# A change to a kernel

A Trainium2 kernel in Tile for eight cores. Each change is traced through the code before it is run; then its result is given, and at the end why.

## The inputs

From the reference program:

~~~python
D_MODEL = 1024
BATCH = 1
SEQ = 1024
DEPTH = 1
SSD_EXPAND = 2
SSD_INNER = SSD_EXPAND * D_MODEL
SSD_HEAD_DIM = 64
SSD_HEADS = SSD_INNER // SSD_HEAD_DIM
SSD_GROUPS = 4
SSD_HEADS_PER_GROUP = SSD_HEADS // SSD_GROUPS
SSD_STATE = 128
SSD_CONV = 4
SSD_CHUNK = 128
SSD_CONV_DIM = SSD_INNER + 2 * SSD_GROUPS * SSD_STATE
POOL_WINDOWS = (2, 4, 8, 16)
POOL_GROUPS = len(POOL_WINDOWS)
POOL_WIDTH = D_MODEL
POOL_GROUP_DIM = POOL_WIDTH // POOL_GROUPS
FFN_HIDDEN = 2816
FFN_CONV = 3
N_BRANCHES = 2
N_MOD = 6
EPS = 1e-6
IN_WIDTH = SSD_INNER + SSD_CONV_DIM + SSD_HEADS + POOL_WIDTH + N_BRANCHES * D_MODEL
kernel_name = "hybrid_ssd_pool_convglu_adaln_block"
_first_inputs = setup_float32
_narrow_inputs = setup_float32
~~~

The reference program's inputs, by name, type and shape, before any split over the cores:

~~~text
x: bfloat16 [1, 1024, 1024]
c: bfloat16 [1, 1024]
w_ada: bfloat16 [1, 1024, 6144]
b_ada: bfloat16 [1, 6144]
g_norm1: bfloat16 [1, 1024]
w_in: bfloat16 [1, 1024, 8224]
ssd_conv_w: bfloat16 [1, 4, 3072]
ssd_conv_b: bfloat16 [1, 3072]
ssd_dt_bias: bfloat16 [1, 32]
ssd_a_log: bfloat16 [1, 32]
ssd_d: bfloat16 [1, 32]
g_ssd_norm: bfloat16 [1, 2048]
w_ssd_out: bfloat16 [1, 2048, 1024]
w_pool_grp: bfloat16 [1, 4, 256, 256]
pool_scale: bfloat16 [1, 1024]
w_pool_out: bfloat16 [1, 1024, 1024]
w_out: bfloat16 [1, 1024, 1024]
g_norm2: bfloat16 [1, 1024]
w_ffn_in: bfloat16 [1, 1024, 5632]
ffn_conv_w: bfloat16 [1, 3, 2816]
ffn_conv_b: bfloat16 [1, 2816]
w_ffn_out: bfloat16 [1, 2816, 1024]
g_final: bfloat16 [1024]
~~~

## The kernel

This version passes the check below. Parts that the changes do not touch are left out, as marked.

~~~python
from contextlib import ExitStack
import numpy as np
import ml_dtypes
import concourse.bass as bass
import concourse.tile as tile
from concourse.libnrt import ArmIdentity, get_dma_mask_from_physical
from concourse import mybir
BF = mybir.dt.bfloat16
F32 = mybir.dt.float32
ALU = mybir.AluOpType
ACTF = mybir.ActivationFunctionType
GROUPS = [list(range(8))]
EPS = 1e-6
NW = 31
def input_shard_spec():
    return {}
def _tables():
    i = np.arange(128)
    ident = np.eye(128, dtype=np.float32)
    tri = (i[:, None] <= i[None, :]).astype(np.float32)
    sel = np.zeros((128, 32), np.float32)
    for s in range(3):
        sel[s * 32 + np.arange(32), np.arange(32)] = 1.0
    consts = np.concatenate([ident, tri, sel], axis=1).astype(ml_dtypes.bfloat16)
    band = np.zeros((8, 128, 3, 128), np.float32)
    for r in range(8):
        w = 2 ** (r // 2 + 1)
        d = i[None, :] - i[:, None]
        inw = ((d >= 0) & (d < w)).astype(np.float32)
        cnt = np.minimum(i + 1, w).astype(np.float32)
        band[r, :, 0] = inw / cnt[None, :] - ident
        band[r, :, 1] = inw / w - ident
        dp = d + 128
        band[r, :, 2] = ((dp >= 0) & (dp < w)).astype(np.float32) / w
    return consts, band.reshape(8 * 128, 384).astype(ml_dtypes.bfloat16)
def kernel(tc: tile.TileContext, ins: dict, outs: list) -> None:
    nc = tc.nc
    V, S, T, G, Q = nc.vector, nc.scalar, nc.tensor, nc.gpsimd, nc.sync
# ... lines 39 to 45 left out
    def xchg(dst, src, pattern, repeat):
        with tc.collective(replica_groups=GROUPS, shared_outs=[dst], sems=1) as cc:
            (rs,) = cc.sems
            kw = {"repeat": pattern} if repeat else {"rearrange": pattern}
            inc = cc.remote_dma_broadcast_einops(dst, src, remote_sem=rs, **kw)
            cc.wait_inc(rs, inc, acquire=[dst])
            return cc.last_trigger
    def after(dma, trig):
        tc.add_manual_dep(
            dma.ins,
            trig.ins.name,
            mybir.DependencyInfo(mybir.DependencyClass.Sync, mybir.DependencyReason.DATA),
            reason="behind the exchange on the DMA engines",
        )
    def arms(engines):
        for arm in tc.SwitchCoreId(engines):
            mates = [ArmIdentity(int(arm) // 8 * 8 + j, n=512) for j in range(8)]
            yield arm, arm.logical % 8, {m.logical % 8: m.pa for m in mates}
    def order(later, first):
        tc.add_manual_dep(
            later.ins,
            first.ins.name,
            mybir.DependencyInfo(mybir.DependencyClass.NoSync, mybir.DependencyReason.DATA),
            reason="queue order",
        )
# ... lines 71 to 77 left out
    ):
        es1 = ExitStack()
        c1 = es1.enter_context(tc.sbuf_pool(name="c1", bufs=1))
        t1 = es1.enter_context(tc.sbuf_pool(name="t1", bufs=2))
        def wtile(shape, name, dt=BF):
            return wt.tile(shape, dt, name=name, tag="w")
        def psA(name="psa"):
            return pA.tile([128, 512], F32, name=name, tag="a")
        rot = [0]
        def psR(name):
            i = rot[0] % 7
            rot[0] += 1
            pool, tag = ((pA, "a"), (pB, "b"), (pA, "a"), (pC, "c"), (pA, "a"), (pB, "b"), (pC, "c"))[i]
            return pool.tile([128, 512], F32, name=name, tag=tag)
        wi = ins["w_in"][0].rearrange("(k p) n -> p k n", p=128)
        wada_v = ins["w_ada"][0].rearrange("(p k) n -> p k n", k=8)
        al32 = cs.tile([128, 32], BF, name="al32")
        S.dma_start(out=al32[:], in_=ins["ssd_a_log"][:, :].partition_broadcast(128))
        c_sb = cs.tile([128, 8], BF, name="c_sb")
        S.dma_start(out=c_sb[:], in_=ins["c"][0].rearrange("(p k) -> p k", k=8))
        xt = [wtile([128, 2, 1024], "xt%d" % q) for q in range(4)]
        def load_x(c):
            return Q.dma_start(out=xt[c // 2][:, c % 2, :], in_=ins["x"][0, 128 * c : 128 * c + 128, :])
# ... lines 101 to 104 left out
        bada0 = cs.tile([1, 256], BF, name="bada0")
# ... lines 106 to 108 left out
        consts = cs.tile([128, 288], BF, name="consts")
        G.dma_start(out=consts[:], in_=consts_d[:, :])
        rows0 = cs.tile([8, 128], BF, name="rows0")
        G.dma_start(out=rows0[:], in_=ins["g_norm1"][0].rearrange("(k c) -> k c", c=128))
        rows1 = cs.tile([32, 128], BF, name="rows1")
# ... lines 114 to 118 left out
            in_=cw[:, 0:2048].rearrange("k (r b c) -> k r b c", r=8, c=128)[:, bass.ds(pid, 1), :, :],
        )
        G.dma_start(
            out=rows1[8:12, :],
            in_=cw[:, 2048:3072].rearrange("k (g c) -> k g c", c=128)[:, bass.ds(par * 4 + grp, 1), :],
        )
        G.dma_start(out=rows1[16:18, :], in_=cb[0:2048].rearrange("(r b c) -> r b c", r=8, c=128)[bass.ds(pid, 1), :, :])
        G.dma_start(
            out=rows1[18:19, :], in_=cb[2048:3072].rearrange("(g c) -> g c", c=128)[bass.ds(par * 4 + grp, 1), :]
        )
        a32 = cs.tile([128, 32], F32, name="a32")
        ia = S.activation(a32[:], al32[:], ACTF.Exp)
        sc = cs.tile([128, 8], BF, name="sc")
        order(S.activation(sc[:], c_sb[:], ACTF.Silu), ia)
        ident = consts[:, 0:128]
        tri = cs.tile([128, 128], F32, name="tri")
        V.tensor_copy(tri[:], consts[:, 128:256])
        sel = consts[0:96, 256:288]
        ones_bf = cs.tile([128, 128], BF, name="ones_bf")
        V.memset(ones_bf[:], 1.0)
        tribig = cs.tile([128, 128], BF, name="tribig")
        V.tensor_scalar(out=tribig[:], in0=tri[:], scalar1=-1.0e30, scalar2=1.0e30, op0=ALU.mult, op1=ALU.add)
        ones_f = cs.tile([128, 128], F32, name="ones_f")
        V.memset(ones_f[:], 1.0)
        mhalf = cs.tile([128, 4], F32, name="mhalf")
        V.memset(mhalf[:], -0.5)
        eps_t = cs.tile([128, 1], F32, name="eps_t")
        V.memset(eps_t[:], EPS)
        i_snd = []
        def mod_part(parts, tag):
            ps = psA("mod")
            for j, (w, col, bt, bc_) in enumerate(parts):
                for k in range(8):
                    T.matmul(ps[:, j : j + 1], w[:, k, col : col + 128], sc[:, k : k + 1], start=(k == 0), stop=False)
                T.matmul(ps[:, j : j + 1], bt[0:1, bc_ : bc_ + 128], ones_bf[0:1, 0:1], start=False, stop=True)
            n = len(parts)
            snd = cs.tile([128, n], F32, name="msnd" + tag)
            i_snd.append(V.tensor_copy(snd[:], ps[:, 0:n]))
            rcv = cs.tile([128, 8, n], F32, name="mrcv" + tag)
            return snd, rcv
        msnd0, mrcv0 = mod_part([(wada0, 128 * j, bada0, 128 * j) for j in range(2)], "0")
        trig0 = xchg(mrcv0[:], msnd0[:], "R p f -> S p R f", True)
        mod0 = mrcv0[:].rearrange("p r f -> p (r f)")
        for c in range(4, 8):
# ... lines 163 to 165 left out
        wdt = c1.tile([128, 8, 4], BF, name="wdt")
# ... lines 167 to 170 left out
        band = c1.tile([128, 3, 128], BF, name="band")
# ... lines 172 to 175 left out
        bada1 = cs.tile([1, 512], BF, name="bada1")
# ... lines 177 to 180 left out
        Q.dma_start(out=wgt[:, :, 128:256], in_=wi[:, :, bass.ds(pid * 128 + 7200, 128)])
        Q.dma_start(out=wgt[:, :, 0:128], in_=wi[:, :, bass.ds(pid * 128 + 6176, 128)])
        uT = [wtile([128, 2, 1024], "uT%d" % q) for q in range(4)]
        x_own = cs.tile([128, 1024], BF, name="x_own")
        Q.dma_start(out=x_own[:], in_=ins["x"][0, bass.ds(pid * 128, 128), :])
        pr = psA("rowsT")
        T.matmul(pr[:, 0:8], rows0[:], consts[0:8, 0:8], start=True, stop=True)
        g1c = cs.tile([128, 8], F32, name="g1c")
        i_g1c = V.tensor_copy(g1c[:], pr[:, 0:8])
        i_msnd0 = i_snd[0]
        a1 = cs.tile([128, 8], F32, name="a1")
        V.scalar_tensor_tensor(out=a1[:], in0=mod0[:, 8:16], scalar=1.0, in1=g1c[:], op0=ALU.add, op1=ALU.mult)
        s1 = mod0[:, 0:8]
        def uT_k(k):
            return uT[k // 2][:, k % 2, :]
        ssq = cs.tile([128, 8], F32, name="ssq")
        rs1 = cs.tile([128, 8], F32, name="rs1")
        diag = c1.tile([128, 8, 128], BF, name="diag", tag="diag")
        snd2 = c1.tile([128, 8, 3, 128], BF, name="snd2")
        junk2 = snd2[:].rearrange("p a b l -> p (a b l)")
        def norm_sq(c, eng):
            src = xt[c // 2][:, c % 2, :]
            if eng == "a":
                return S.activation(junk2[:, 0:1024], src, ACTF.Square, accum_out=ssq[:, c : c + 1])
            return V.scalar_tensor_tensor(
                out=junk2[:, 1024:2048], in0=src, scalar=1.0, in1=src, op0=ALU.mult, op1=ALU.mult,
                accum_out=ssq[:, c : c + 1],
            )
        def norm_rs(c0, c1_):
            hs = slice(c0, c1_)
            ve = t1.tile([128, 4], F32, name="ve")
            n = c1_ - c0
            V.tensor_scalar(out=ve[:, 0:n], in0=ssq[:, hs], scalar1=1.0 / 1024, scalar2=EPS, op0=ALU.mult, op1=ALU.add)
            ip = G.tensor_tensor(out=rs1[:, hs], in0=ve[:, 0:n], in1=mhalf[:, 0:n], op=ALU.pow)
            for c in range(c0, c1_):
                idg = V.tensor_scalar(out=diag[:, c, :], in0=ident, scalar1=rs1[:, c : c + 1], scalar2=None, op0=ALU.mult)
            return ip, idg
        def make_uT(half):
            ev = {}
            for k in range(8):
                ps = psR("xT")
                for i in range(4):
                    c = 4 * half + i
                    T.matmul(
                        ps[:, 128 * i : 128 * i + 128],
                        xt[c // 2][:, c % 2, 128 * k : 128 * k + 128],
                        diag[:, c, :],
                        start=True,
                        stop=True,
                    )
                dst = uT_k(k)[:, 512 * half : 512 * half + 512]
                if k % 2 == 0:
                    ev["a"] = S.activation(dst, ps[:], ACTF.Identity, bias=s1[:, k : k + 1], scale=a1[:, k : k + 1])
                else:
                    ev["v"] = V.tensor_scalar(
                        out=dst, in0=ps[:], scalar1=a1[:, k : k + 1], scalar2=s1[:, k : k + 1], op0=ALU.mult, op1=ALU.add
                    )
            return ev
# ... lines 239 to 250 left out
        sd4 = cs.tile([128, 4], BF, name="sd4")
        lates.append(G.dma_start(out=sd4[:], in_=ins["ssd_d"][:, bass.ds(pid * 4, 4)].partition_broadcast(128)))
        db4 = cs.tile([128, 4], BF, name="db4")
        lates.append(G.dma_start(out=db4[:], in_=ins["ssd_dt_bias"][:, bass.ds(pid * 4, 4)].partition_broadcast(128)))
# ... lines 255 to 259 left out
        norm_rs(4, 8)
        pr1 = psA("rowsT1")
        T.matmul(pr1[:, 0:32], rows1[:], consts[0:32, 0:32], start=True, stop=True)
        colT = cs.tile([128, 32], F32, name="colT")
        V.tensor_copy(colT[:], pr1[:, 0:32])
        gcol = cs.tile([128, 2], BF, name="gcol")
        V.tensor_copy(gcol[:], colT[:, 20:22])
        T_last = [None]
        def proj(ps, w, col, half, k0=0, k1=8):
            first = None
            for k in range(k0, k1):
                i = T.matmul(
                    ps[:],
                    w[:, k, col : col + 128],
                    uT_k(k)[:, 512 * half : 512 * half + 512],
                    start=(k == 0),
                    stop=(k == 7),
                )
                first = first or i
            T_last[0] = i
            return first
        post = [c1.tile([128, 1024], BF, name="post%d" % q) for q in range(2)]
        bcp = c1.tile([128, 2, 1024], BF, name="bcp")
        post += [bcp[:, 0, :], bcp[:, 1, :]]
        def tapcol(blk, k):
            i = k * 2 + blk if blk < 2 else 8 + k
            return colT[:, i : i + 1]
# ... lines 287 to 289 left out
        def conv_pair(blks, half):
            o = 512 * half
            accs, raws = [], []
            for blk in blks:
                ps = psR("proj")
                w, col = ((wxs, 128 * blk) if blk < 2 else (wBC, 128 * (blk - 2)))
                prs.append((proj(ps, w, col, half), T_last[0]))
                rw = raw[blk // 2][:, blk % 2, :]
                S.copy(rw[:, o : 512 + o], ps[:])
                acc = t1.tile([128, 512], F32, name="acc")
                G.tensor_scalar(
                    out=acc[:], in0=rw[:, o : 512 + o], scalar1=tapcol(blk, 3), scalar2=colT[:, 16 + blk : 17 + blk], op0=ALU.mult, op1=ALU.add
                )
                accs.append(acc)
                raws.append(rw)
            for k in (2, 1, 0):
                d = 3 - k
                lo = d if half == 0 else 0
                for blk, rw, acc in zip(blks, raws, accs):
                    V.scalar_tensor_tensor(
                        out=acc[:, lo:512],
                        in0=rw[:, o + lo - d : o + 512 - d],
                        scalar=tapcol(blk, k),
                        in1=acc[:, lo:512],
                        op0=ALU.mult,
                        op1=ALU.add,
                    )
            for blk, acc in zip(blks, accs):
                dst = post[blk][:, o : o + 512] if blk < 2 else bcp[:, bass.ds(par, 1), o : o + 512]
                src = acc[:] if blk < 2 else acc[:].unsqueeze(1)
                silus.append(S.activation(dst, src, ACTF.Silu))
        dx = cs.tile([128, 8, 4], F32, name="dx")
        dt = cs.tile([128, 32], F32, name="dt")
        nda = cs.tile([128, 8, 4], F32, name="nda")
        nac = cs.tile([128, 64], F32, name="nac")
        etot = cs.tile([128, 32], F32, name="etot")
        dif = cs.tile([128, 32], F32, name="dif")
        dte = cs.tile([128, 32], F32, name="dte")
        spl = cs.tile([128, 3, 32], BF, name="spl")
        acT = cs.tile([96, 128], BF, name="acT")
        def dt_proj():
            ps = psA("dtp")
            for c in range(8):
                for k in range(8):
# ... lines 334 to 340 left out
            idx = V.tensor_tensor(
                out=dx[:],
                in0=ps[:, 0:32].rearrange("p (c h) -> p c h", h=4),
                in1=db4[:].unsqueeze(1).to_broadcast([128, 8, 4]),
                op=ALU.add,
            )
            na = cs.tile([128, 8, 4], F32, name="na")
            V.scalar_tensor_tensor(out=na[:], in0=dx[:], scalar=-1.0, in1=dx[:], op0=ALU.mult, op1=ALU.min)
            ex = cs.tile([128, 8, 4], F32, name="ex")
            S.activation(ex[:], na[:], ACTF.Exp)
            ln = cs.tile([128, 8, 4], F32, name="ln")
            i_ln.append(S.activation(ln[:], ex[:], ACTF.Ln, bias=1.0))
            return ln, idx
        def dt_rest(ln):
            V.scalar_tensor_tensor(
                out=dt[:].rearrange("p (c h) -> p c h", h=4), in0=dx[:], scalar=0.0, in1=ln[:], op0=ALU.max, op1=ALU.add
            )
            V.tensor_tensor(
                out=nda[:],
                in0=dt[:].rearrange("p (c h) -> p c h", h=4),
                in1=a32[:, bass.ds(V_pid * 4, 4)].unsqueeze(1).to_broadcast([128, 8, 4]),
                op=ALU.mult,
            )
        def dt_acum():
            nda2 = nda[:].rearrange("p c h -> p (c h)")
            ps2 = psA("acp")
            i_acp = T.matmul(ps2[:, 0:32], tri[:], nda2, start=True, stop=True)
            order(i_acp, i_zp[1])
            T.matmul(ps2[:, 32:64], ones_f[:], nda2, start=True, stop=True)
            V.tensor_copy(nac[:], ps2[:, 0:64])
            V.tensor_tensor(out=dif[:], in0=nac[:, 0:32], in1=nac[:, 32:64], op=ALU.subtract)
            V.tensor_copy(spl[:, 0, :], nac[:, 0:32])
            r1 = cs.tile([128, 32], F32, name="r1")
            V.tensor_tensor(out=r1[:], in0=nac[:, 0:32], in1=spl[:, 0, :], op=ALU.subtract)
            V.tensor_copy(spl[:, 1, :], r1[:])
            r2 = cs.tile([128, 32], F32, name="r2")
            V.tensor_tensor(out=r2[:], in0=r1[:], in1=spl[:, 1, :], op=ALU.subtract)
            V.tensor_copy(spl[:, 2, :], r2[:])
        def dt_split():
            ps3 = psA("act")
            T.matmul(ps3[0:96, 0:128], spl[:].rearrange("p a b -> p (a b)"), ident, start=True, stop=True)
            V.tensor_copy(acT[:], ps3[0:96, 0:128])
        V_pid = pid
# ... lines 384 to 387 left out
        i_bcp = silus[-1]
        with tc.collective(replica_groups=GROUPS, shared_outs=[bcp[:]], sems=1, alternate_barrier_sems=True) as cb2:
            for arm, rank, by_rank in arms([mybir.EngineType.Pool]):
                mask = get_dma_mask_from_physical(by_rank[rank].phys, by_rank[rank ^ 1].phys)
                cb2.remote_dma(
                    bcp[:, rank % 2, :],
                    bcp[:, rank % 2, :],
                    remote_sem=cb2.sems[0],
                    pid=by_rank[rank ^ 1].pnc,
                    routing_id=by_rank[rank ^ 1].rid,
                    dma_engine_mask=mask,
                )
                cb2.wait_inc(cb2.sems[0], mask.bit_count(), acquire=[bcp[:]])
        ln, idx = dt_proj()
        dd = c1.tile([128, 2, 128], BF, name="dd")
        dcol = cs.tile([128, 2], F32, name="dcol")
        for b in range(2):
            for h in range(2):
                i = V.tensor_copy(dcol[64 * h : 64 * h + 64, b : b + 1], sd4[64 * h : 64 * h + 64, 2 * b + h : 2 * b + h + 1])
                order(i, idx)
            V.tensor_scalar(out=dd[:, b, :], in0=ident, scalar1=dcol[:, b : b + 1], scalar2=None, op0=ALU.mult)
        dt_rest(ln)
        conv_pair((0, 1), 1)
        i_zp = []
        sz = c1.tile([128, 2, 1024], BF, name="sz")
        def z_block(b, half):
            ps = psR("proj")
            i = proj(ps, wz, 128 * b, half)
            order(i, prs[-1][1])
            i_zp.append(T_last[0])
            o = 512 * half
            silus.append(S.activation(sz[:, b, o : o + 512], ps[:], ACTF.Silu))
            order(silus[-1], i_ln[0])
        snd1 = c1.tile([128, 8, 2, 128], BF, name="snd1")
        rcv1 = cs.tile([128, 8, 2, 128], BF, name="rcv1")
        rcv2 = cs.tile([128, 8, 3, 128], BF, name="rcv2")
        snd3 = c1.tile([128, 8, 128], BF, name="snd3")
        rcv3 = cs.tile([128, 8, 128], BF, name="rcv3")
        st = cs.tile([128, 4, 64], F32, name="st")
        stb = [cs.tile([128, 4, 64], BF, name="stb%d" % q) for q in range(2)]
        def ssd_pre(half):
            o = 512 * half
            p1b = psA("tpB")[:].bitcast(BF)
            BT = t1.tile([128, 4, 128], BF, name="BT")
            for i in range(4):
                T.transpose(p1b[:, 128 * i : 128 * i + 128], post[2][:, o + 128 * i : o + 128 * i + 128], ident)
            S.copy(BT[:].rearrange("p a b -> p (a b)"), p1b[:, 0:512])
            p3 = psA("cb")
            for i in range(4):
                sl = slice(o + 128 * i, o + 128 * i + 128)
                T.matmul(p3[:, 128 * i : 128 * i + 128], post[2][:, sl], post[3][:, sl], start=True, stop=True)
            cbm = t1.tile([128, 4, 128], BF, name="cbm")
            V.tensor_copy(cbm[:].rearrange("p c l -> p (c l)"), p3[:])
            p2b = psA("tpX")[:].bitcast(BF)
            for i in range(4):
                for b in range(2):
                    T.transpose(
                        p2b[:, 256 * i + 128 * b : 256 * i + 128 * b + 128],
                        post[b][:, o + 128 * i : o + 128 * i + 128],
                        ident,
                    )
            xdt = t1.tile([128, 4, 4, 64], BF, name="xdt")
            V.tensor_tensor(
                out=xdt[:].rearrange("p c h q -> p (c h) q"),
                in0=p2b.rearrange("p (c q) -> p c q", q=64),
                in1=dt[:, 16 * half : 16 * half + 16].unsqueeze(2).to_broadcast([128, 16, 64]),
                op=ALU.mult,
            )
            xde = t1.tile([128, 4, 4, 64], BF, name="xde")
            return BT, xdt, xde, cbm
        def ssd_A(c, pre):
# ... lines 459 to 461 left out
            bc = pB.tile([128, 4, 128], F32, name="bc", tag="b")
            for h in range(4):
                T.matmul(
                    bc[:, h, :],
                    sel[:, 4 * c + h : 4 * c + h + 1].to_broadcast([96, 128]),
                    acT[:],
                    start=(h == 0),
                    stop=False,
                    skip_group_check=True,
                )
            Cp = None
            if c > 0:
                E = t1.tile([128, 4, 128], BF, name="E")
                S.activation(E[:], bc[:], ACTF.Exp, scale=-1.0)
                Cp = t1.tile([128, 4, 128], BF, name="Cp")
                G.tensor_tensor(
                    out=Cp[:], in0=E[:], in1=post[3][:, tok].unsqueeze(1).to_broadcast([128, 4, 128]), op=ALU.mult
                )
            i_mask = T.matmul(
                bc[:].rearrange("p h l -> p (h l)"),
                ident,
                tribig[:].unsqueeze(1).to_broadcast([128, 4, 128]),
                start=False,
                stop=True,
                skip_group_check=True,
            )
            dec = t1.tile([128, 4, 128], BF, name="dec")
            for h in range(4):
                i_dec = S.activation(
                    dec[:, h, :], bc[:, h, :], ACTF.Exp, bias=nac[:, 4 * c + h : 4 * c + h + 1], scale=-1.0
                )
                order(i_dec, exps[1])
            G.tensor_tensor(
                out=xde[:, i, :, :],
                in0=xdt[:, i, :, :],
                in1=dte[:, 4 * c : 4 * c + 4].unsqueeze(2).to_broadcast([128, 4, 64]),
                op=ALU.mult,
            )
            return dec, Cp, i_mask
        def ssd_M(c, pre, dec):
            M = t1.tile([128, 4, 128], BF, name="M")
            V.tensor_tensor(
                out=M[:], in0=dec[:], in1=pre[3][:, c % 4, :].unsqueeze(1).to_broadcast([128, 4, 128]), op=ALU.mult
            )
            return M
        def ssd_B(c, pre, M, Cp):
            BT, xdt, xde, cbm = pre
            i = c % 4
            tok = slice(128 * c, 128 * c + 128)
            yb = pC.tile([128, 512], F32, name="yb", tag="c")
            for b in range(2):
                T.matmul(
                    yb[:, 128 * b : 128 * b + 128], dd[:, b, :], post[b][:, tok], start=True, stop=False,
                    skip_group_check=True,
                )
                for hh in range(2):
                    h = 2 * b + hh
                    T.matmul(
                        yb[64 * hh : 64 * hh + 64, 128 * b : 128 * b + 128],
                        xdt[:, i, h, :],
                        M[:, h, :],
                        start=False,
                        stop=(c == 0),
                        skip_group_check=True,
                    )
                    if c > 0:
                        last = T.matmul(
                            yb[64 * hh : 64 * hh + 64, 128 * b : 128 * b + 128],
                            stb[(c - 1) % 2][:, h, :],
                            Cp[:, h, :],
                            start=False,
                            stop=True,
                            skip_group_check=True,
                        )
            if c < 7:
                sp = pD.tile([128, 512], F32, name="sp", tag="d")
                T.matmul(
                    sp[:, 0:256], BT[:, i, :], xde[:, i, :, :].rearrange("p h q -> p (h q)"), start=True, stop=True
                )
                spv = sp[:, 0:256].rearrange("p (h q) -> p h q", q=64)
                if c == 0:
                    V.tensor_copy(st[:], spv)
                else:
                    for h in range(4):
                        V.scalar_tensor_tensor(
                            out=st[:, h, :],
                            in0=st[:, h, :],
                            scalar=etot[:, 4 * c + h : 4 * c + h + 1],
                            in1=spv[:, h, :],
                            op0=ALU.mult,
                            op1=ALU.add,
                        )
                G.tensor_copy(stb[c % 2][:], st[:])
            yz = t1.tile([128, 2, 128], BF, name="yz")
            V.tensor_tensor(
                out=yz[:], in0=yb[:, 0:256].rearrange("p (b l) -> p b l", l=128), in1=sz[:, :, tok], op=ALU.mult
            )
            sq = t1.tile([128, 2, 128], BF, name="sq")
            V.tensor_tensor(out=sq[:], in0=yz[:], in1=yz[:], op=ALU.mult)
            i_s2 = V.tensor_tensor(
                out=snd2[:, c, 0:2, :], in0=yz[:], in1=gcol[:].unsqueeze(2).to_broadcast([128, 2, 128]), op=ALU.mult
            )
            return yb, sq, i_s2
        def ssd_C(c, yb, sq, _):
            for b in range(2):
                last = T.matmul(yb[:, 256:384], ones_bf[:], sq[:, b, :], start=(b == 0), stop=(b == 1))
            S.copy(snd2[:, c, 2, :], yb[:, 256:384])
            return last
        ptok = c1.tile([128, 8, 128], BF, name="ptok", tag="diag")
        def gate_units(q, half, dst, behind=None):
            hold = {}
            def first():
                hold["ps"] = psA("gate")
                i0 = proj(hold["ps"], wgt, 128 * q, half, 0, 4)
                if behind is not None:
                    order(i0, behind)
            def second():
                proj(hold["ps"], wgt, 128 * q, half, 4, 8)
                S.activation(
                    dst[:, 4 * half : 4 * half + 4], hold["ps"][:].rearrange("p (c l) -> p c l", l=128), ACTF.Tanh, scale=0.5
                )
            return [first, second]
        def ptok_units(half):
            hold = {}
            def part(i0):
                if i0 == 0:
                    hold["ps"] = psA("ptok")
                ps = hold["ps"]
                for i in range(i0, i0 + 2):
# ... lines 591 to 599 left out
                if i0 == 2:
                    S.copy(ptok[:, 4 * half : 4 * half + 4, :], ps[:].rearrange("p (c l) -> p c l", l=128))
            return [lambda: part(0), lambda: part(2)]
        def band_unit(half):
            ps = psA("pool")
            for i in range(4):
                c = 4 * half + i
                T.matmul(
                    ps[:, 128 * i : 128 * i + 128], ptok[:, c, :], band[:, 0 if c == 0 else 1, :], start=True, stop=(c == 0)
                )
                if c > 0:
                    T.matmul(ps[:, 128 * i : 128 * i + 128], ptok[:, c - 1, :], band[:, 2, :], start=False, stop=True)
            V.tensor_copy(snd1[:, 4 * half : 4 * half + 4, 1, :], ps[:].rearrange("p (c l) -> p c l", l=128))
        units = ptok_units(0) + ptok_units(1)
# ... lines 614 to 616 left out
        def fill(n):
            for _ in range(n):
                if units:
                    units.pop(0)()
# ... lines 621 to 627 left out
        exps = [
            S.activation(etot[:], nac[:, 32:64], ACTF.Exp, scale=-1.0),
            S.activation(dte[:], dif[:], ACTF.Exp),
        ]
        for e in exps:
            for i in silus:
                order(e, i)
        msnd1, mrcv1 = mod_part([(wada1[j // 2], 128 * (j % 2), bada1, 128 * j) for j in range(4)], "1")
        trig1 = xchg(mrcv1[:], msnd1[:], "R p f -> S p R f", True)
        mod1 = mrcv1[:].rearrange("p r f -> p (r f)")
        esx = ExitStack()
        cx = esx.enter_context(tc.collective(replica_groups=GROUPS, shared_outs=[rcv1[:], rcv2[:], rcv3[:]], sems=3))
        st_A, st_B, i_bc = {}, {}, {}
        for c in range(8):
            dec, Cp, i_bc[c] = ssd_A(c, pre[c // 4])
            if c == 6:
                m16 = cs.tile([128, 32], BF, name="m16")
                i_m16 = V.tensor_copy(m16[:], mod1)
                prm = psA("modT")
                i_mt = T.matmul(prm[0:32, 0:128], m16[:], ident, start=True, stop=True)
                mrow = cs.tile([32, 128], BF, name="mrow")
                V.tensor_scalar(out=mrow[:], in0=prm[0:32, 0:128], scalar1=0.5, scalar2=None, op0=ALU.mult)
                order(i_mt, i_bc[5])
                order(i_m16, st_B[4][2])
            if c == 6:
                units += gate_units(0, 0, snd3, i_bc[6])
            fill(1)
            if c > 0:
                st_B[c - 1] = ssd_B(c - 1, pre[(c - 1) // 4], *st_A[c - 1])
            if c == 1:
                pre.append(ssd_pre(1))
            elif c != 3:
                fill(1)
            M = ssd_M(c, pre[c // 4], dec)
            st_A[c] = (M, Cp)
            if c > 1:
                ssd_C(c - 2, *st_B[c - 2])
        fill(99)
        inc1 = cx.remote_dma_broadcast_einops(rcv1[:], snd1[:], remote_sem=cx.sems[0], rearrange="R p S b l -> S p R b l")
        st_B[7] = ssd_B(7, pre[1], *st_A[7])
        ssd_C(6, *st_B[6])
        last7 = ssd_C(7, *st_B[7])
        inc2 = cx.remote_dma_broadcast_einops(rcv2[:], snd2[:], remote_sem=cx.sems[1], rearrange="R p S b l -> S p R b l")
        gates_d = nc.dram_tensor("gate_rows", [32, 128], BF)
        i_gd = Q.dma_start(out=gates_d[:, :], in_=mrow[:])
        after(i_gd, cx.last_trigger)
        gate1b = cs.tile([128, 1024], BF, name="gate1b")
        gate2b = cs.tile([128, 1024], BF, name="gate2b")
        for t, r in ((gate1b, 0), (gate2b, 24)):
            after(
                Q.dma_start(
                    out=t[:], in_=gates_d[r : r + 8, :].rearrange("(o r) c -> o (r c)", o=1).partition_broadcast(128)
                ),
                i_gd,
            )
        for u in gate_units(0, 1, snd3, last7):
            u()
        inc3 = cx.remote_dma_broadcast_einops(rcv3[:], snd3[:], remote_sem=cx.sems[2], rearrange="R p S l -> S p R l")
        trig3 = cx.last_trigger
        cx.wait_inc(cx.sems[0], inc1, acquire=[rcv1[:]])
        cx.wait_inc(cx.sems[1], inc2, acquire=[rcv2[:]])
        cx.wait_inc(cx.sems[2], inc3, acquire=[rcv3[:]])
        esx.close()
        wpg = wtile([128, 4, 2, 256], "wpg")
        after(Q.dma_start(out=wpg[:], in_=ins["w_pool_grp"][0].rearrange("g (i p) n -> p g i n", p=128)), i_bcp)
# ... lines 693 to 707 left out
        rows2 = cs.tile([128, 128], BF, name="rows2")
        rows3 = cs.tile([128, 128], BF, name="rows3")
# ... lines 710 to 713 left out
        after(Q.dma_start(out=rows2[66:88, :], in_=ins["ffn_conv_b"][0].rearrange("(i c) -> i c", c=128)), trig1)
        after(Q.dma_start(out=rows3[0:8, :], in_=ins["g_norm2"][0].rearrange("(k c) -> k c", c=128)), trig1)
        after(Q.dma_start(out=rows3[8:16, :], in_=ins["pool_scale"][0].rearrange("(k c) -> k c", c=128)), trig1)
# ... lines 717 to 725 left out
        es2 = ExitStack()
        c2 = es2.enter_context(tc.sbuf_pool(name="c2", bufs=1, reuse_waits="tile"))
        t2 = es2.enter_context(tc.sbuf_pool(name="t2", bufs=2, reuse_waits="tile"))
        gfin = c2.tile([128, 1024], BF, name="gfin")
        after(Q.dma_start(out=gfin[:], in_=ins["g_final"].rearrange("(o d) -> o d", o=1).partition_broadcast(128)), trig3)
        pr2 = psA("rowsT")
        T.matmul(pr2[:, 0:128], rows2[:], ident, start=True, stop=True)
        T.matmul(pr2[:, 128:256], rows3[:], ident, start=True, stop=True)
        fcol = cs.tile([128, 88], F32, name="fcol")
        V.tensor_copy(fcol[:], pr2[:, 0:88])
        g2col = cs.tile([128, 16], F32, name="g2col")
        V.tensor_copy(g2col[:], pr2[:, 128:144])
        psc = g2col[:, 8:16]
        a2 = cs.tile([128, 8], F32, name="a2")
        V.scalar_tensor_tensor(out=a2[:], in0=mod1[:, 16:24], scalar=1.0, in1=g2col[:, 0:8], op0=ALU.add, op1=ALU.mult)
        s2 = mod1[:, 8:16]
        pb = c2.tile([128, 8, 128], BF, name="pb")
        for half in range(2):
            ps = psA("pg")
            for jj in range(4):
                j = 4 * half + jj
# ... lines 747 to 755 left out
            V.tensor_tensor(
                out=pb[:, 4 * half : 4 * half + 4, :],
                in0=ps[:].rearrange("p (c l) -> p c l", l=128),
                in1=psc[:, 4 * half : 4 * half + 4].unsqueeze(2).to_broadcast([128, 4, 128]),
                op=ALU.mult,
            )
        mb_ = c2.tile([128, 22 * 128], BF, name="mb", tag="sA")
        mb = mb_[:, 0:2048].bitcast(F32).rearrange("p (a b) -> p a b", b=128)
        for half in range(2):
            ps = psA("yb2")
            for jj in range(4):
                j = 4 * half + jj
                for k in range(8):
                    T.matmul(
                        ps[:, 128 * jj : 128 * jj + 128],
                        wpo[k // 2][:, k % 2, 128 * j : 128 * j + 128],
                        pb[:, k, :],
                        start=(k == 0),
                        stop=(k == 7),
                    )
            V.scalar_tensor_tensor(
                out=mb[:, 4 * half : 4 * half + 4, :],
                in0=rcv1[:, 4 * half : 4 * half + 4, 0, :],
                scalar=1.0,
                in1=ps[:].rearrange("p (c l) -> p c l", l=128),
                op0=ALU.add,
                op1=ALU.mult,
            )
        vl = c2.tile([128, 8, 128], F32, name="vl", tag="sC")
        vs = vl[:, 0:4, :]
        rv = rcv2[:].rearrange("p (g t) b l -> p g t b l", t=2)
        V.tensor_tensor(out=vs, in0=rv[:, :, 0, 2, :], in1=rv[:, :, 1, 2, :], op=ALU.add)
        lnv = vl[:, 4:8, :]
        S.activation(lnv, vs, ACTF.Ln, bias=eps_t[:], scale=1.0 / 512)
        rsg = c2.tile([128, 4, 128], BF, name="rsg")
        S.activation(rsg[:], lnv, ACTF.Exp, scale=-0.5)
        yn_ = c2.tile([128, 22 * 128], BF, name="yn", tag="sB")
        yn = yn_[:, 0:2048].rearrange("p (a b) -> p a b", b=128)
        for g in range(4):
            i_yn = V.tensor_tensor(
                out=yn[:, 4 * g : 4 * g + 4, :].rearrange("p (r b) l -> p r b l", b=2),
                in0=rcv2[:, 2 * g : 2 * g + 2, 0:2, :],
                in1=rsg[:, g, :].unsqueeze(1).unsqueeze(1).to_broadcast([128, 2, 2, 128]),
                op=ALU.mult,
            )
        for q in range(4):
            i = V.tensor_tensor(
                out=wou[q][:], in0=wou[q][:], in1=gate1b[:].unsqueeze(1).to_broadcast([128, 2, 1024]), op=ALU.mult
            )
            order(i, i_yn)
        mT = c2.tile([128, 8, 128], BF, name="mT")
        for half in range(2):
            ps = psA("ya")
            for jj in range(4):
                j = 4 * half + jj
                for k in range(16):
                    T.matmul(
                        ps[:, 128 * jj : 128 * jj + 128],
                        wso[k // 2][:, k % 2, 128 * j : 128 * j + 128],
                        yn[:, k, :],
# ... lines 816 to 818 left out
            ga = t2.tile([128, 4, 128], F32, name="ga")
            V.scalar_tensor_tensor(
# ... lines 821 to 823 left out
                in1=ps[:].rearrange("p (c l) -> p c l", l=128),
                op0=ALU.add,
                op1=ALU.mult,
            )
            V.tensor_tensor(
                out=mT[:, 4 * half : 4 * half + 4, :], in0=ga[:], in1=mb[:, 4 * half : 4 * half + 4, :], op=ALU.add
            )
        h1b = c2.tile([128, 1024], BF, name="h1b")
        h1 = c2.tile([128, 1024], F32, name="h1")
        ssh = cs.tile([128, 3], F32, name="ssh")
        h1src = []
        pieces = ((0, 512), (512, 768), (768, 1024))
        for hh, (n0, n1) in enumerate(pieces):
            ps = psA("mix")
            sl = slice(n0, n1)
            po = ps[:, 0 : n1 - n0]
            T.matmul(po, ident, x_own[:, sl], start=True, stop=False)
            for k in range(8):
                T.matmul(po, mT[:, k, :], wou[k // 2][:, k % 2, sl], start=False, stop=(k == 7))
            junk = t2.tile([128, 512], BF, name="junkA")
            S.activation(junk[:, 0 : n1 - n0], po, ACTF.Square, accum_out=ssh[:, hh : hh + 1])
            V.tensor_copy(h1b[:, sl], po)
            h1src.append((sl, po))
# ... lines 847 to 865 left out
        def rs_of(ss, name):
            v1 = cs.tile([128, 1], F32, name=name + "v")
            V.tensor_tensor(out=v1[:], in0=ss[:, 0:1], in1=ss[:, 1:2], op=ALU.add)
            v2 = cs.tile([128, 1], F32, name=name + "w")
            V.tensor_scalar(out=v2[:], in0=v1[:], scalar1=1.0 / 1024, scalar2=EPS, op0=ALU.mult, op1=ALU.add)
            v3 = cs.tile([128, 1], F32, name=name + "u")
            V.tensor_scalar(out=v3[:], in0=ss[:, 2:3], scalar1=1.0 / 1024, scalar2=v2[:], op0=ALU.mult, op1=ALU.add)
            r = cs.tile([128, 1], F32, name=name + "r")
            G.tensor_tensor(out=r[:], in0=v3[:], in1=mhalf[:, 0:1], op=ALU.pow)
            return r
        rs2 = rs_of(ssh, "rs2")
        dg2 = cs.tile([128, 128], BF, name="dg2")
        V.tensor_scalar(out=dg2[:], in0=ident, scalar1=rs2[:], scalar2=None, op0=ALU.mult)
        vT = c2.tile([128, 8, 128], BF, name="vT")
        for half in range(2):
            ps = psA("vT")
            for i in range(4):
                k = 4 * half + i
                T.matmul(ps[:, 128 * i : 128 * i + 128], h1b[:, 128 * k : 128 * k + 128], dg2[:], start=True, stop=True)
            for i in range(4):
                k = 4 * half + i
                if half == 0:
                    S.activation(
                        vT[:, k, :], ps[:, 128 * i : 128 * i + 128], ACTF.Identity, bias=s2[:, k : k + 1], scale=a2[:, k : k + 1]
                    )
                else:
                    V.tensor_scalar(
# ... lines 893 to 896 left out
                        op0=ALU.mult,
                        op1=ALU.add,
                    )
        for sl, po in h1src:
            S.copy(h1[:, sl], po)
        NB = 22
        gbuf = c2.tile([128, NB, 130], BF, name="gbuf")
        act = c2.tile([128, 22 * 128], BF, name="act", tag="sA")[:].rearrange("p (a b) -> p a b", b=128)
        sil = c2.tile([128, 22 * 128], BF, name="sil", tag="sB")[:].rearrange("p (a b) -> p a b", b=128)
        hrcv = c2.tile([128, 9, 2 * NB], BF, name="hrcv")
        V.memset(hrcv[:, 0, :], 0.0)
        for i0 in range(0, NB, 4):
            n = min(4, NB - i0)
            ps = psR("fg")
            for i in range(n):
                for k in range(8):
# ... lines 913 to 919 left out
                    )
            S.copy(gbuf[:, i0 : i0 + n, 2:130], ps[:, 0 : 128 * n].rearrange("p (c l) -> p c l", l=128))
            fa = t2.tile([128, 4, 128], F32, name="fa")
            for i in range(n):
                ii = i0 + i
                G.tensor_scalar(
# ... lines 926 to 929 left out
                    op0=ALU.mult,
                    op1=ALU.add,
                )
                for k in (1, 0):
                    V.scalar_tensor_tensor(
# ... lines 935 to 938 left out
                        op0=ALU.mult,
                        op1=ALU.add,
                    )
            S.activation(sil[:, i0 : i0 + n, 2:128], fa[:, 0:n, 2:128], ACTF.Silu)
        hsnd = cs.tile([128, NB, 2], BF, name="hsnd")
        V.tensor_copy(hsnd[:], gbuf[:, :, 128:130])
        trigh = xchg(hrcv[:, 1:9, :], hsnd[:].rearrange("p i t -> p (i t)"), "R p f -> S p R f", True)
        V.tensor_copy(gbuf[:, :, 0:2], hrcv[:, bass.ds(pid, 1), :].rearrange("p o (i t) -> p (o i) t", t=2))
        fe = cs.tile([128, NB, 2], F32, name="fe")
        ft = cs.tile([128, NB, 2], F32, name="ft")
        def bc2(k):
            return fcol[:, 22 * k : 22 * k + 22].unsqueeze(2).to_broadcast([128, NB, 2])
        V.tensor_tensor(out=fe[:], in0=gbuf[:, :, 2:4], in1=bc2(2), op=ALU.mult)
        V.tensor_tensor(out=fe[:], in0=fe[:], in1=bc2(3), op=ALU.add)
# ... lines 953 to 976 left out
        h2 = c2.tile([128, 1024], F32, name="h2", tag="sC")
        ssf = cs.tile([128, 3], F32, name="ssf")
        fin = c2.tile([128, 1024], BF, name="fin")
        orc = [wtile([128, 2, 1024], "orc%d" % q) for q in range(4)]
        own = out[0].rearrange("(r p) d -> p r d", p=128)
        with tc.collective(replica_groups=GROUPS, shared_outs=[t[:] for t in orc], sems=7) as cc:
            for hh, (n0, n1) in enumerate(pieces):
# ... lines 984 to 993 left out
                junk = t2.tile([128, 512], BF, name="junkA")
# ... lines 995 to 1002 left out
            for arm, rank, by_rank in arms([mybir.EngineType.Pool, mybir.EngineType.SP, mybir.EngineType.Activation]):
                masks = {r: get_dma_mask_from_physical(by_rank[r].phys, by_rank[0].phys) for r in range(1, 8)}
                if rank == 0:
                    cc.wait_entry_barrier(synchronizes=[])
                    Q.dma_start(out=own[:, 0, :], in_=fin[:])
                    for r in (1, 4, 2, 5, 3, 6, 7):
                        land = orc[r // 2][:, r % 2, :]
                        cc.wait_inc(cc.sems[r - 1], masks[r].bit_count(), acquire=[land])
                        (Q if r < 4 else S).dma_start(out=own[:, r, :], in_=land)
                else:
# ... lines 1013 to 1022 left out
~~~

## The check

Each version is built for the chip and then run in the instruction-level simulator with its race detector on. The run must end, and the outputs must be finite and agree with the reference within bounds. A version can fail by a data race, a semaphore race, a deadlock, NaN or inf, wrong values, a read of memory that it has not written, or a refusal by the build. The simulator fills memory that was never written with NaN and refuses most reads of bytes that still belong to an earlier tile. Tile gives a tile its slot at its first write; tiles of one tag take their slots in the order in which the code first writes them, while other ready work may be reordered; a deadlock over slots is found when the kernel is built. The race detector takes semaphore waits and drains, with what follows from them, as order. Queue order serves between TensorE's matmuls and transposes, except in the row-tile case below; on another engine it does not order a compute instruction's write after an earlier compute instruction's read, whatever the distance. It also counts as data races, when nothing orders them, two engines on one PSUM bank and 32-partition quadrant, reads included; two matmuls from different row tiles of one tiling mode into one bank and quadrant; and two Pool instructions in which different Q7 cores both read or both write the same 16 partitions, the cores being counted from each operand's start partition. A wait on an engine's compute instruction covers its earlier compute instructions. Most reads of SBUF or PSUM bytes last written under another tensor's name are refused, padding included.

## Change 1, to the kernel above

~~~diff
--- before.py
+++ after.py
@@ -134,6 +134,8 @@
         tri = cs.tile([128, 128], F32, name="tri")
         V.tensor_copy(tri[:], consts[:, 128:256])
         sel = consts[0:96, 256:288]
+        c512 = cs.tile([128, 1], BF, name="c512")
+        V.memset(c512[:], 1.0 / 512)
         ones_bf = cs.tile([128, 128], BF, name="ones_bf")
         V.memset(ones_bf[:], 1.0)
         tribig = cs.tile([128, 128], BF, name="tribig")
@@ -196,8 +198,8 @@
         ssq = cs.tile([128, 8], F32, name="ssq")
         rs1 = cs.tile([128, 8], F32, name="rs1")
         diag = c1.tile([128, 8, 128], BF, name="diag", tag="diag")
-        snd2 = c1.tile([128, 8, 3, 128], BF, name="snd2")
-        junk2 = snd2[:].rearrange("p a b l -> p (a b l)")
+        sz = c1.tile([128, 2, 1024], BF, name="sz")
+        junk2 = sz[:].rearrange("p b l -> p (b l)")
         def norm_sq(c, eng):
             src = xt[c // 2][:, c % 2, :]
             if eng == "a":
@@ -409,7 +411,6 @@
         dt_rest(ln)
         conv_pair((0, 1), 1)
         i_zp = []
-        sz = c1.tile([128, 2, 1024], BF, name="sz")
         def z_block(b, half):
             ps = psR("proj")
             i = proj(ps, wz, 128 * b, half)
@@ -420,7 +421,8 @@
             order(silus[-1], i_ln[0])
         snd1 = c1.tile([128, 8, 2, 128], BF, name="snd1")
         rcv1 = cs.tile([128, 8, 2, 128], BF, name="rcv1")
-        rcv2 = cs.tile([128, 8, 3, 128], BF, name="rcv2")
+        rcv2 = cs.tile([128, 8, 258], BF, name="rcv2")
+        snd2 = c1.tile([128, 8, 258], BF, name="snd2")
         snd3 = c1.tile([128, 8, 128], BF, name="snd3")
         rcv3 = cs.tile([128, 8, 128], BF, name="rcv3")
         st = cs.tile([128, 4, 64], F32, name="st")
@@ -559,13 +561,13 @@
             sq = t1.tile([128, 2, 128], BF, name="sq")
             V.tensor_tensor(out=sq[:], in0=yz[:], in1=yz[:], op=ALU.mult)
             i_s2 = V.tensor_tensor(
-                out=snd2[:, c, 0:2, :], in0=yz[:], in1=gcol[:].unsqueeze(2).to_broadcast([128, 2, 128]), op=ALU.mult
+                out=snd2[:, c, 0:256].rearrange("p (b l) -> p b l", b=2), in0=yz[:], in1=gcol[:].unsqueeze(2).to_broadcast([128, 2, 128]), op=ALU.mult
             )
             return yb, sq, i_s2
         def ssd_C(c, yb, sq, _):
             for b in range(2):
-                last = T.matmul(yb[:, 256:384], ones_bf[:], sq[:, b, :], start=(b == 0), stop=(b == 1))
-            S.copy(snd2[:, c, 2, :], yb[:, 256:384])
+                last = T.matmul(yb[:, 256:257], sq[:, b, :], c512[:], start=(b == 0), stop=(b == 1))
+            S.copy(snd2[:].bitcast(F32)[:, c, 128:129], yb[:, 256:257])
             return last
         ptok = c1.tile([128, 8, 128], BF, name="ptok", tag="diag")
         def gate_units(q, half, dst, behind=None):
@@ -667,7 +669,7 @@
         st_B[7] = ssd_B(7, pre[1], *st_A[7])
         ssd_C(6, *st_B[6])
         last7 = ssd_C(7, *st_B[7])
-        inc2 = cx.remote_dma_broadcast_einops(rcv2[:], snd2[:], remote_sem=cx.sems[1], rearrange="R p S b l -> S p R b l")
+        inc2 = cx.remote_dma_broadcast_einops(rcv2[:], snd2[:], remote_sem=cx.sems[1], rearrange="R p S f -> S p R f")
         gates_d = nc.dram_tensor("gate_rows", [32, 128], BF)
         i_gd = Q.dma_start(out=gates_d[:, :], in_=mrow[:])
         after(i_gd, cx.last_trigger)
@@ -781,20 +783,29 @@
                 op0=ALU.add,
                 op1=ALU.mult,
             )
-        vl = c2.tile([128, 8, 128], F32, name="vl", tag="sC")
-        vs = vl[:, 0:4, :]
-        rv = rcv2[:].rearrange("p (g t) b l -> p g t b l", t=2)
-        V.tensor_tensor(out=vs, in0=rv[:, :, 0, 2, :], in1=rv[:, :, 1, 2, :], op=ALU.add)
-        lnv = vl[:, 4:8, :]
-        S.activation(lnv, vs, ACTF.Ln, bias=eps_t[:], scale=1.0 / 512)
+        rv = rcv2[:].bitcast(F32).rearrange("p (g t) f -> p g t f", t=2)
+        vs = cs.tile([128, 4, 1], F32, name="vs")
+        i_vs = V.scalar_tensor_tensor(
+            out=vs[:], in0=rv[:, :, 0, 128:129], scalar=EPS, in1=rv[:, :, 1, 128:129], op0=ALU.add, op1=ALU.add
+        )
+        rsg4 = cs.tile([128, 4], F32, name="rsg4")
+        G.tensor_tensor(out=rsg4[:], in0=vs[:].rearrange("p g o -> p (g o)"), in1=mhalf[:], op=ALU.pow)
+        dg4 = c2.tile([128, 4, 128], BF, name="dg4")
         rsg = c2.tile([128, 4, 128], BF, name="rsg")
-        S.activation(rsg[:], lnv, ACTF.Exp, scale=-0.5)
+        psg = psA("rsg")
+        for g in range(4):
+            V.tensor_scalar(out=dg4[:, g, :], in0=ident, scalar1=rsg4[:, g : g + 1], scalar2=None, op0=ALU.mult)
+            T.matmul(psg[:, 128 * g : 128 * g + 128], ones_bf[:], dg4[:, g, :], start=True, stop=True)
+            if g % 2:
+                S.copy(
+                    rsg[:, g - 1 : g + 1, :].rearrange("p g l -> p (g l)"), psg[:, 128 * g - 128 : 128 * g + 128]
+                )
         yn_ = c2.tile([128, 22 * 128], BF, name="yn", tag="sB")
         yn = yn_[:, 0:2048].rearrange("p (a b) -> p a b", b=128)
         for g in range(4):
             i_yn = V.tensor_tensor(
                 out=yn[:, 4 * g : 4 * g + 4, :].rearrange("p (r b) l -> p r b l", b=2),
-                in0=rcv2[:, 2 * g : 2 * g + 2, 0:2, :],
+                in0=rcv2[:, 2 * g : 2 * g + 2, 0:256].rearrange("p r (b l) -> p r b l", b=2),
                 in1=rsg[:, g, :].unsqueeze(1).unsqueeze(1).to_broadcast([128, 2, 2, 128]),
                 op=ALU.mult,
             )
~~~

### Trace

1. The hunks in order.
 - `c512`: new BF [128,1] tile in `cs`, V memset to 1/512.
 - `sz` moves up, and `junk2` becomes a view of `sz` instead of `snd2`. The later `sz` line is removed.
 - `rcv2` and `snd2` become [128,8,258] BF; `snd2` is now created beside `rcv2`.
 - `ssd_B`: the product goes to `snd2[:, c, 0:256]`.
 - `ssd_C`: the matmul output is `yb[:, 256:257]`, stationary `sq`, moving `c512`; S copies it to an F32 view of `snd2`, column 128.
 - Exchange pattern for `inc2`: "R p S f -> S p R f".
 - Tail: `vl` (tag sC), the Ln and the Exp are removed. New `vs`, `rsg4`, `dg4` and PSUM tile `psg` (tag "a"); a Pool pow; four V scalings, four matmuls, two S copies. The `yn` input is re-sliced.

2. `junk2`. `sz` holds 2*1024 = 2048 elements; `junk2[:, 0:1024]` is the S half and `junk2[:, 1024:2048]` the V half, both in range. Could junk survive into `yz`? `sz[:, b, o : o + 512]` with b, half in 0..1 covers [0:512], [512:1024] of each b, all 2048 elements, provided all four `z_block` calls are made. Those calls are in left-out lines; `ssd_B` read `sz[:, :, tok]` for c = 0..7 before, so all four regions had to be written in the version that passes. A new dependency is the S Silu into `sz[:, 1, ...]` after the V junk write: one tile, so Tile records a write after write and makes S wait. The norms precede the projections, whose `uT` depends on them, so the wait points backwards and no cycle arises. The name is the same tile throughout.

3. `snd2` bytes. A row of one chunk is 258*2 = 516 bytes, 129 F32 words. `snd2[:].bitcast(F32)[:, c, 128:129]` starts at byte 516c + 512, for c = 0, 3, 7: 512, 2060, 4124, multiples of 4. V writes bytes 516c to 516c+511, S writes the last four. No overlap and no gap: for c = 0..7 all 4128 bytes are written before `inc2`. Does every c get `ssd_C`? The loop gives `ssd_C(c - 2)` for c = 2..7, i.e. 0..5; then `ssd_C(6, ...)` and `ssd_C(7, ...)`. All eight precede the remote DMA in the code, and Tile tracks its reads of the whole tile.

4. `ssd_C` matmul. `lhsT.T @ rhs` with `sq[:, b, :]` [128 channels, 128 tokens] and `c512` [128,1] gives [128 tokens, 1], the shape of `yb[:, 256:257]`. b = 0 starts, b = 1 adds. The start clears the bank's written bits: does it damage columns 0:256? The Trainium skill's PSUM page says bits are cleared, not data, and that group has finished because `sq` is computed from `yz`, which reads `yb[:, 0:256]`. The read by V thus comes before the new matmul, and the S copy waits for the matmul. The sum is over 256 channels divided by 512. 1/512 is a power of two, exact in bf16. A one-column output is also what `mod_part` writes. The F32 write by S goes to SBUF, where any of these dtypes is legal.

5. Exchange. Source [p, S, f] and destination [p, R, f] have the same shape [128,8,258]; the pattern has the form that `rcv3`/`snd3` use, so each row is 516 contiguous bytes. Sender chunk S reaches core S in slot R. The semaphore, `inc2` and `wait_inc(..., acquire=[rcv2[:]])` are unchanged in kind; `inc2` is returned by the call, not a constant. Core S therefore has, at partition l, the partial mean square of its token l from rank R.

6. Could packing an F32 into a BF row raise a NaN on the way? The low half of an F32 word, taken as bf16, can show an all-ones exponent. No arithmetic reads it so: `yn` takes `rcv2[..., 0:256]` only, and `vs` takes the F32 view. The exchange has equal dtypes at both ends and is a copy, so bits survive. Whether the simulator inspects copied bf16 values for NaN is not decided by the printed lines; this stays a residual risk.

7. `vs`. `rcv2` as F32 is [128,8,129]; split (g t) gives [128,4,2,129]; `rv[:, :, 0, 128:129]` is [128,4,1], matching `vs`. Value: (part0 + EPS) + part1 = sum/512 + EPS, the argument of the former Ln. Both inputs are SBUF tensors starting at partition 0, so the two-input hazard of VectorE does not arise. The groups pair ranks (0,1), ..., (6,7), as `2 * g : 2 * g + 2` does.

8. Pow on Pool: in0 [128,4], `mhalf[:]` [128,4] of -0.5, output [128,4] F32, all SBUF, the same operation as in `norm_rs`. `vs` comes from V and `rsg4` goes to V; Tile supplies both waits. All operands start at partition 0, so each Q7 core touches only its own 16 partitions, and no cross-core access appears.

9. Broadcast. `dg4[:, g, :]` is `ident` times a per-partition F32 scalar; `ones_bf.T @ dg4` puts rsg(l) in column l on all partitions. g = 0..3 uses columns 0:128 to 384:512, one 2 KiB bank. At g = 1, S copies `psg[:, 0:256]` into `rsg[:, 0:2, :]`; at g = 3, `psg[:, 256:512]` into `rsg[:, 2:4, :]`. Shapes are 256 on both sides. Can the g = 2 matmul write the bank during the first S copy? Tile serializes any same-bank pair of two engines within a tensor, so it waits. Starts at g = 1..3 clear bits only; no later accumulation needs them. The F32 result holds one bf16 value plus zeros, so the bf16 copy is exact: `rsg` is rounded once, in `dg4`.

10. Slots and space. `psg` enters tag "a" between "yb2" and "ya". The yb2 tiles are freed by V ops that need `rcv1` and the matmuls of `wpo` and `pb`, all earlier in code; `psg` is freed by S copies that need `rcv2`. Nothing needed by these depends on a later tag-"a" tile. The three "mix" tiles come after `psg` is finished, so the peak is unchanged. `snd2` and `rcv2` each shrink by 2016 bytes; `dg4` adds 1024 in `c2`, and the three small tiles add little. `sC` keeps its 4096-byte size through `h2` and has lost its first user, so one wait fewer.

11. Removed names. `eps_t` loses a reader but is harmless. `vl`, `lnv` have no printed reader left. `yn` reads `rcv2[:, 2g:2g+2, 0:256]` split as (b l), [128,2,2,128], the same as `out` and the `rsg` broadcast; bytes match what `ssd_B` wrote. `order(i, i_yn)` is still backed by a defined `i_yn`.

12. Weighing. Shapes, scaling, waits and banks close. The riskiest new access is the F32 column inside the BF `snd2`: closed by `[:, c, 128:129]` on write and `128:129` on the F32 view of `rcv2` after its `acquire`. The residual doubt is a NaN-looking half word in the copy (step 6), followed by an effect in left-out lines. The forecast is a pass.

Verdict before the run: it passes the check (chance of passing: 77 in 100).

### Result

The version produced NaN or inf.

~~~text
concourse.bass_interp.WorkerFailure: Worker process crashed during simulation: 1 (exit code 1), 2 (exit code 1), 4 (exit code 1), 5 (exit code 1), 6 (exit code 1), 7 (exit code 1), 8 (exit code 1)
Worker 1 raised bass_rust.NonfiniteError: snd2_1593 has 1 nan elements, 0.0030281007751937986%
(The other workers' errors are in this exception's `raised`, and on stderr.)
~~~

## Trying a fix

Step 6 names it: 0.00302810% is 1 of 33024 = 128 * 258, one bf16 chunk of `snd2`, where a low half of the F32 column reads as NaN. The exchange needs F32 elements at both ends; F32 tiles give that, their high halves being real bf16 values.

~~~diff
--- before.py
+++ after.py
@@ -422,6 +422,6 @@
         snd1 = c1.tile([128, 8, 2, 128], BF, name="snd1")
         rcv1 = cs.tile([128, 8, 2, 128], BF, name="rcv1")
-        rcv2 = cs.tile([128, 8, 258], BF, name="rcv2")
-        snd2 = c1.tile([128, 8, 258], BF, name="snd2")
+        rcv2 = cs.tile([128, 8, 129], F32, name="rcv2")
+        snd2 = c1.tile([128, 8, 129], F32, name="snd2")
         snd3 = c1.tile([128, 8, 128], BF, name="snd3")
         rcv3 = cs.tile([128, 8, 128], BF, name="rcv3")
@@ -562,5 +562,5 @@
             V.tensor_tensor(out=sq[:], in0=yz[:], in1=yz[:], op=ALU.mult)
             i_s2 = V.tensor_tensor(
-                out=snd2[:, c, 0:256].rearrange("p (b l) -> p b l", b=2), in0=yz[:], in1=gcol[:].unsqueeze(2).to_broadcast([128, 2, 128]), op=ALU.mult
+                out=snd2[:].bitcast(BF)[:, c, 0:256].rearrange("p (b l) -> p b l", b=2), in0=yz[:], in1=gcol[:].unsqueeze(2).to_broadcast([128, 2, 128]), op=ALU.mult
             )
             return yb, sq, i_s2
@@ -568,5 +568,5 @@
             for b in range(2):
                 last = T.matmul(yb[:, 256:257], sq[:, b, :], c512[:], start=(b == 0), stop=(b == 1))
-            S.copy(snd2[:].bitcast(F32)[:, c, 128:129], yb[:, 256:257])
+            S.copy(snd2[:, c, 128:129], yb[:, 256:257])
             return last
         ptok = c1.tile([128, 8, 128], BF, name="ptok", tag="diag")
@@ -784,5 +784,5 @@
                 op1=ALU.mult,
             )
-        rv = rcv2[:].bitcast(F32).rearrange("p (g t) f -> p g t f", t=2)
+        rv = rcv2[:].rearrange("p (g t) f -> p g t f", t=2)
         vs = cs.tile([128, 4, 1], F32, name="vs")
         i_vs = V.scalar_tensor_tensor(
@@ -806,5 +806,5 @@
             i_yn = V.tensor_tensor(
                 out=yn[:, 4 * g : 4 * g + 4, :].rearrange("p (r b) l -> p r b l", b=2),
-                in0=rcv2[:, 2 * g : 2 * g + 2, 0:256].rearrange("p r (b l) -> p r b l", b=2),
+                in0=rcv2[:].bitcast(BF)[:, 2 * g : 2 * g + 2, 0:256].rearrange("p r (b l) -> p r b l", b=2),
                 in1=rsg[:, g, :].unsqueeze(1).unsqueeze(1).to_broadcast([128, 2, 2, 128]),
                 op=ALU.mult,
~~~

Each of the 129 words per chunk is now a finite F32: 128 words take sign and exponent from a finite bf16 product, and the last is the partial mean square. Bytes, offsets and tile sizes stay the same, as do the pattern and the counts. The new risk is the three-dimensional bitcast from F32 to BF, or a later fault in the tail that the crash hid. Both look small, so a pass is likely. Chance of passing: 86 in 100.

The patched version passed the check.

The run confirms that the check passes once both tiles are F32 and the bf16 parts are views. It does not show whether `rcv2` had to change too, and the patched version was not run on a chip. The patch only quiets the check: bytes, offsets and order stay as they were, and nothing of the change is given up. "128 words" in the forecast is per partition and chunk. No other printed send packs F32 into a BF tile.

## Why change 1 failed

The deciding rule is borne out by the run that passed: a send that copies its source, as this one does, is tested for finiteness in the dtype of its operand. Before the change `S.copy(snd2[:, c, 2, :], yb[:, 256:384])` stored rounded bf16 sums, finite in that dtype.

On a chip the broadcast would copy the same bytes with equal dtypes at both ends, and `vs` would read them as F32: only the checker objects (not run).

The trace in hindsight. Step 6 saw that the low half "can show an all-ones exponent", then set it aside with "No arithmetic reads it so" and "this stays a residual risk". It left open whether copied values are tested, though the check fails a version by NaN or inf and does not limit that to arithmetic.

The size was never worked out. As bf16, 256 of 65536 patterns have an all-ones exponent, 1 in 256. The printed shapes give 128 tokens times 8 chunks, 1024 words a core and 8192 over eight cores. If the low bits are evenly spread, that is about four non-finite halves a core and 32 in all. A rare event became a near certainty once the send `remote_dma_broadcast_einops(rcv2[:], snd2[:], ...)` carried a BF operand. Step 12 therefore ranked as residual what should have led.

Step 5's bytes and step 3's offsets (512, 2060, 4124) recount correctly, and the patched version keeps them. So do the 2016 bytes saved per tile in step 10. No second fault showed in the run.

To carry over. When a change packs F32 words into a tile declared BF and a send carries those words as BF, read the low half of each word as bf16, multiply the 1-in-256 chance of a non-finite pattern by the number of words sent, and treat the transfer as a place where the simulator looks. Declaring the tile F32 and viewing the bf16 part instead keeps the tested words finite, as long as the bf16 and F32 values themselves are finite.
